# A change to a kernel

A Trainium2 kernel in Tile for eight cores. Each change is traced through the code before it is run; then its result is given, and at the end why.

## The inputs

From the reference program:

~~~python
D_MODEL = 1024
BATCH = 1
SEQ = 2048
DEPTH = 2
CHUNK = 64
N_EVEN = (DEPTH + 1) // 2
N_ODD = DEPTH // 2
A_WIDTH = D_MODEL // 2
A_HEAD_DIM = 128
A_HEADS = A_WIDTH // A_HEAD_DIM
A_SUB = 8
A_NSUB = CHUNK // A_SUB
B_WIDTH = D_MODEL // 2
B_HEAD_DIM = 64
B_HEADS = B_WIDTH // B_HEAD_DIM
B_DECAY_LORA = 64
B_ICL_LORA = 64
B_VRES_LORA = 32
C_WIDTH = D_MODEL
C_BLOCKS = 4
C_BLOCK_DIM = C_WIDTH // C_BLOCKS
C_CONV = 4
C_POW = 8.0
EVEN_SPLITS = (A_WIDTH, 2 * A_WIDTH, 3 * A_WIDTH, 4 * A_WIDTH, 4 * A_WIDTH + B_WIDTH, 4 * A_WIDTH + 2 * B_WIDTH, 4 * A_WIDTH + 3 * B_WIDTH, 4 * A_WIDTH + 4 * B_WIDTH)
EVEN_COLS = 4 * A_WIDTH + 5 * B_WIDTH
ODD_COLS = 2 * C_WIDTH
DEEPNORM_ALPHA = (2.0 * DEPTH) ** 0.25
DEEPNORM_BETA = (8.0 * DEPTH) ** -0.25
LN_EPS = 1e-5
RMS_EPS = 1e-6
B_GN_EPS = B_HEAD_DIM * 1e-5
kernel_name = 'hybrid_hgrn2_rwkv7_rglru_deepnorm_encoder'
_first_inputs = setup_float32
_narrow_inputs = setup_float32
~~~

The reference program's inputs, by name, type and shape, before any split over the cores:

~~~text
x: bfloat16 [1, 2048, 1024]
c: bfloat16 [1, 1024]
ada_w: bfloat16 [2, 1024, 3072]
ada_b: bfloat16 [2, 3072]
ln_g: bfloat16 [2, 1024]
ln_b: bfloat16 [2, 1024]
ev_w_in: bfloat16 [1, 1024, 4608]
ev_w_out: bfloat16 [1, 1024, 1024]
a_lb_logits: bfloat16 [1, 512]
a_norm_g: bfloat16 [1, 512]
b_mu: bfloat16 [1, 5, 512]
b_w0: bfloat16 [1, 512]
b_w1: bfloat16 [1, 512, 64]
b_w2: bfloat16 [1, 64, 512]
b_a0: bfloat16 [1, 512]
b_a1: bfloat16 [1, 512, 64]
b_a2: bfloat16 [1, 64, 512]
b_kk: bfloat16 [1, 512]
b_ka: bfloat16 [1, 512]
b_rk: bfloat16 [1, 8, 64]
b_gn_g: bfloat16 [1, 512]
b_gn_b: bfloat16 [1, 512]
b_vmu: bfloat16 [0, 512]
b_v0: bfloat16 [0, 512]
b_v1: bfloat16 [0, 512, 32]
b_v2: bfloat16 [0, 32, 512]
od_w_in: bfloat16 [1, 1024, 2048]
od_conv_w: bfloat16 [1, 4, 1024]
od_conv_b: bfloat16 [1, 1024]
od_wa: bfloat16 [1, 4, 256, 256]
od_ba: bfloat16 [1, 4, 256]
od_wx: bfloat16 [1, 4, 256, 256]
od_bx: bfloat16 [1, 4, 256]
od_lam: bfloat16 [1, 1024]
od_w_out: bfloat16 [1, 1024, 1024]
~~~

## The kernel

This version passes the check below. Parts that the changes do not touch are left out, as marked.

~~~python
import ml_dtypes
import numpy as np
import concourse.bass as bass
from concourse import mybir
ACT = mybir.ActivationFunctionType
ALU = mybir.AluOpType
AX = mybir.AxisListType
BF = mybir.dt.bfloat16
F32 = mybir.dt.float32
U16 = mybir.dt.uint16
GROUPS = [list(range(8))]
SQRT2 = 2.0 ** 0.5
EXPM05 = float(np.exp(-0.5))
LEVELS_A = (1, 2, 4, 8, 16)
# ... lines 15 to 21 stand in the diff
    eye = (p == f).astype(np.float32)
    strict = (p < f).astype(np.float32)
    incl = (p <= f).astype(np.float32)
    bd = ((p // 64) == (f // 64)).astype(np.float32)
    bd2 = ((p // 64) == np.arange(2)[None, :]).astype(np.float32)
    eye64 = ((p % 64) == np.arange(64)[None, :]).astype(np.float32)
    c16 = np.concatenate([eye, strict, incl, strict, incl, bd, bd2, eye64], 1)
    ma = []
    s, t = p % 32, np.arange(32)[None, :]
    ma.append(s == t)
    for m in LEVELS_A:
        ma.append(((s // m) % 2 == 0) & (t // m == s // m + 1))
    mb, mbt = [], []
    for m in LEVELS_B:
        up = ((p // m) % 2 == 0) & (f // m == p // m + 1)
        mb.append(up)
        pass
    cu = np.concatenate(ma + mb, 1).astype(np.uint16)
    cf = np.concatenate([eye, np.tile((np.arange(8) % 2)[None, :], (128, 1))], 1).astype(np.float32)
    return c16.astype(ml_dtypes.bfloat16), cu, cf
def kernel(tc, ins, outs):
    nc = tc.nc
    V, S, G, T = nc.vector, nc.scalar, nc.gpsimd, nc.tensor
    pid = nc.partition_id()
    head = pid // 2
    par = pid % 2
    c16n, cun, cfn = _constants()
    def tt(out, a, b, op=ALU.mult, e=None):
        (e or V).tensor_tensor(out=out, in0=a, in1=b, op=op)
    def ts(out, a, s1, s2=None, op0=ALU.mult, op1=ALU.add, e=None):
        if s2 is None:
            (e or V).tensor_scalar(out=out, in0=a, scalar1=s1, scalar2=None, op0=op0)
        else:
            (e or V).tensor_scalar(out=out, in0=a, scalar1=s1, scalar2=s2, op0=op0, op1=op1)
    def stt(out, a, s, b, op0=ALU.mult, op1=ALU.add):
        V.scalar_tensor_tensor(out=out, in0=a, scalar=s, in1=b, op0=op0, op1=op1)
    def act(out, a, f, bias=None, scale=None):
        kw = {}
        if bias is not None:
            kw["bias"] = bias
        if scale is not None:
            kw["scale"] = scale
        S.activation(out=out, in_=a, func=f, **kw)
# ... lines 65 to 71 stand in the diff
                for d in shape[1:]:
                    n *= d
                if n <= 1024:
                    return sp.tile(list(shape), dt, name=name)
                for sz, bufs in CLS:
                    if n <= sz:
                        flat = sp.tile([128, sz // 2], BF, name=name, tag=f"c{sz}", bufs=bufs)
                        v = flat[0:shape[0], 0:n // 2]
                        if dt != BF:
                            v = v.bitcast(dt)
                        if len(shape) > 2:
                            nm = "abcdef"[:len(shape) - 1]
                            v = v.rearrange("p (" + " ".join(nm) + ") -> p " + " ".join(nm), **{a: d for a, d in zip(nm, shape[1:])})
# ... lines 85 to 169 stand in the diff
        epsc = cp.tile([128, 3], F32, name="epsc")
# ... lines 171 to 183 stand in the diff
                    T.matmul(pm[:, i:i + 1], lhsT=ada[:, l, k, 128 * i:128 * i + 128], rhs=cond[:, k:k + 1], start=(k == 0), stop=(k == 7))
            mo = cp.tile([128, 4], F32, name=f"mo{l}")
            V.memset(mo[:, 3:4], 0.0)
            tt(mo[:, 0:3], pm[:, 0:3], adab[:, l, :], ALU.add)
            me = cp.tile([128, 8, 4], F32, name=f"me{l}")
            with tc.collective(replica_groups=GROUPS, shared_outs=[me[:]], sems=1) as cc:
                inc = cc.remote_dma_broadcast_einops(me[:], mo[:], remote_sem=cc.sems[0], repeat="R p f -> S p R f")
                cc.wait_inc(cc.sems[0], inc, acquire=[me[:]])
# ... lines 192 to 227 stand in the diff
            for m in range(2):
                for k in range(8):
                    T.matmul(pzz[:, m, :], lhsT=wz[:, k, 128 * (2 * mh + m):128 * (2 * mh + m) + 128], rhs=hTo[:, k].rearrange("p c t -> p (c t)"),
                             start=(k == 0), stop=(k == 7))
            act(zT[:, 2 * mh:2 * mh + 2, :], pzz[:], ACT.Copy)
        php = sml(shape=(128, 2, 256))
        for j in range(2):
            for m in range(4):
                T.matmul(php[:, j, :], lhsT=wl1[:, j, m].rearrange("p q n -> p (q n)"), rhs=zT[:, m, :], start=(m == 0), stop=(m == 3))
        hp = st([128, 2, 2, 128], name="hp")
        V.tensor_copy(out=hp[:].rearrange("p j c t -> p j (c t)"), in_=php[:])
        hall = st([128, 8, 2, 2, 128], name="hall")
        with tc.collective(replica_groups=GROUPS, shared_outs=[hall[:]], sems=1) as cc:
# ... lines 241 to 257 stand in the diff
                for i, q in enumerate(grp):
                    for k in range(8):
                        T.matmul(PH[64:128, i:i + 1], lhsT=wB[:, k, q, :], rhs=H[k // 2][:, 7, k % 2, 0, 127:128], start=(k == 0), stop=(k == 7))
            for i, q in enumerate(grp):
                if q < 3:
                    u = st([128, 1032], name=f"U{q}")
# ... lines 264 to 278 stand in the diff
        for q in range(3):
            tmp = sb.tile([128, 1024], BF, name="lerp_t", tag="lerp_t")
            o = st([128, 1024], name=f"lp{q}")
            ts(tmp[:], U[q][:, 0:1024], vf[:, q:q + 1])
            stt(o[:], U[q][:, 1:1025], om[:, q:q + 1], tmp[:])
            rkv.append(o)
# ... lines 285 to 287 left out
        for c in range(2):
            tt(hid[:, c, :, 1:128], h5[:, 0, c, :, 1:128], h5[:, 1, c, :, 0:127], ALU.add)
            tt(hid[:, c, 1:8, 0:1], h5[:, 0, c, 1:8, 0:1], h5[:, 1, c, 0:7, 127:128], ALU.add)
        tt(hid[:, 1, 0, 0:1], h5[:, 0, 1, 0, 0:1], h5[:, 1, 0, 7, 127:128], ALU.add)
        V.tensor_copy(out=hid[:, 0, 0, 0:1], in_=h5[:, 0, 0, 0, 0:1])
        hidf = hid[:].rearrange("p c r t -> p (c r t)")
        act(hidf[0:64, :], hidf[0:64, :], ACT.Tanh)
        half = cp.tile([128, 4], F32, name="half")
        ts(half[:, 0:2], vf[:, 3:5], 0.5)
        ts(half[:, 2:3], vf[:, 6:7], 0.5)
        ts(half[:, 3:4], vf[:, 6:7], -0.5, 1.0)
        nkk = cp.tile([128, 1], F32, name="nkk")
        ts(nkk[:], vf[:, 5:6], -1.0)
        tha = st([128, 1024], F32, name="tha")
        ld = st([128, 1024], F32, name="ld")
        for q, (dst, hc) in enumerate(((ld, 0), (tha, 1))):
            pl = big()
            for n in range(2):
                for c in range(2):
                    T.matmul(pl[64 * c:64 * c + 64, 512 * n:512 * n + 512], lhsT=lo2[64 * q:64 * q + 64, :],
# ... lines 308 to 316 left out
        V.tensor_tensor_scan(out=Bcf, data0=rst[:].rearrange("p j t -> p (j t)"), data1=ld[:], initial=0.0, op0=ALU.mult, op1=ALU.add)
        cm = cp.tile([128, 8], F32, name="cm")
        V.tensor_copy(out=cm[:], in_=Bc[:, :, 63])
# ... lines 320 to 366 left out
        for jh in range(2):
            pt = sml(BF, (128, 4, 2, 128))
            for j in range(4):
                sl = slice(128 * (4 * jh + j), 128 * (4 * jh + j) + 128)
# ... lines 371 to 375 left out
        for j4 in range(4):
            pt = sml(BF, (128, 2, 3, 128))
            for jj in range(2):
                j = 2 * j4 + jj
                T.transpose(pt[:, jj, 0, :], AR[:, j, 0, :], ident)
                T.transpose(pt[:, jj, 1, :], Bt[:, j, :], ident)
                T.transpose(pt[:, jj, 2, :], Kt[:, j, :], ident)
            V.tensor_copy(out=RW[:, 2 * j4:2 * j4 + 2, :, 0, :], in_=pt[:, :, 0, :].rearrange("p j (c n) -> p j c n", c=2))
            act(TBK[:, 2 * j4:2 * j4 + 2].rearrange("p j q c n -> p j q (c n)"), pt[:, :, 1:3, :], ACT.Copy)
        pbn = sml(shape=(128, 8, 2))
        for j in range(8):
            T.matmul(pbn[:, j, :], lhsT=bon[:, 128 * j:128 * j + 128], rhs=bd2, start=True, stop=True)
        bs = cp.tile([128, 8, 2], F32, name="bs")
        V.tensor_copy(out=bs[:], in_=pbn[:])
        SC = st([128, 8, 2, 4, 128], name="SC")
        for j in range(8):
            for c in range(2):
                ps = sml(shape=(128, 4, 128))
                pr = slice(64 * c, 64 * c + 64)
                T.matmul(ps[:, 0:2, :], lhsT=Bt[pr, j, :], rhs=AR[pr, j], start=True, stop=True)
                T.matmul(ps[:, 2:4, :], lhsT=Kt[pr, j, :], rhs=AR[pr, j], start=True, stop=True)
                tt(SC[:, j, c], ps[:], mask4)
        for c in range(2):
            pv = sml(shape=(128, 8, 64))
            for j in range(8):
                T.matmul(pv[:, j, :], lhsT=SC[:, j, c, 2, :], rhs=VG[:, j, 0, c, :], start=True, stop=True)
            act(RW[:, :, c, 1, :], pv[:], ACT.Copy)
        Y = st([128, 16, 128], name="Y")
        X = st([128, 16, 128], name="X")
        Q = st([128, 16, 128], name="Q")
# ... lines 406 to 411 stand in the diff
            px = sml(BF, (128, 4, 128))
# ... lines 413 to 434 stand in the diff
            pw = sml(shape=(128, 4, 128))
            for i in range(4):
                T.matmul(pw[:, i, :], lhsT=Y[:, 4 * g + i, :], rhs=RWf[:, 4 * g + i, :], start=True, stop=True)
            act(WZ[:, 4 * g:4 * g + 4].rearrange("p j q n -> p j (q n)"), pw[:], ACT.Copy)
        GT = st([128, 8, 64], name="GT")
        GH = st([128, 8, 64], F32, name="GH")
        pg = sml(shape=(128, 8, 64))
# ... lines 442 to 444 left out
        tt(GT[:], pg[:], eye64.unsqueeze(1).broadcast_to([128, 8, 64]), ALU.add)
        ph = sml(shape=(128, 8, 64))
# ... lines 447 to 450 left out
        tt(GH[:], ph[:], gs_[:].unsqueeze(2).broadcast_to([128, 8, 64]))
        Rh = st([128, 8, 128], name="Rh")
        for jh in range(2):
            pr_ = sml(shape=(128, 4, 128))
# ... lines 455 to 458 left out
            tt(Rh[:, 4 * jh:4 * jh + 4, :], pr_[:], AR[:, 4 * jh:4 * jh + 4, 1, :], ALU.add)
        Sall = st([128, 8, 64], name="Sall")
        G.memset(Sall[0:64, 0, :], 0.0)
# ... lines 462 to 466 left out
        for c in range(2):
            py = big(shape=(128, 8, 64))
# ... lines 469 to 488 left out
        V.tensor_reduce(out=s1[:], in_=Yb[:], axis=AX.X, op=ALU.add)
        V.tensor_reduce(out=s2[:], in_=Ysq[:], axis=AX.X, op=ALU.add)
        ts(s1[:], s1[:], 1.0 / 64)
        ts(s2[:], s2[:], 1.0 / 64)
        m2 = cp.tile([128, 2, 8], F32, name="m2")
        tt(m2[:], s1[:], s1[:])
        tt(s2[:], s2[:], m2[:], ALU.subtract)
        act(s2[:], s2[:], ACT.Ln, bias=epsc[:, 0:1])
        act(s2[:], s2[:], ACT.Exp, scale=-0.5)
        yn = st([128, 2, 8, 64], name="yn")
        def bc(t):
            return t[:].unsqueeze(3).broadcast_to([128, 2, 8, 64])
        tt(Yb[:], Yb[:], bc(s1), ALU.subtract)
        tt(yn[:], Yb[:], bc(s2))
        tt(yn[:], yn[:], gnb[:, 0, :].unsqueeze(1).unsqueeze(1).broadcast_to([128, 2, 8, 64]))
        tt(yn[:], yn[:], gnb[:, 1, :].unsqueeze(1).unsqueeze(1).broadcast_to([128, 2, 8, 64]), ALU.add)
        bv = st([128, 2, 8, 64], name="bv")
        tt(bv[:], VG[:, :, 0].rearrange("p j c n -> p c j n"), bs[:].rearrange("p j c -> p c j").unsqueeze(3).broadcast_to([128, 2, 8, 64]))
        tt(yn[:], yn[:], bv[:], ALU.add)
        tt(SBb[:].rearrange("p j c n -> p c j n"), yn[:], VG[:, :, 1].rearrange("p j c n -> p c j n"))
        qh = st([128, 8, 128], name="qh")
        q0 = st([128, 8, 128], name="q0")
        khA = st([128, 8, 128], name="khA")
        fA = st([128, 1024], F32, name="fA")
        pq_ = big()
        pf_ = big()
# ... lines 515 to 521 stand in the diff
        for n in range(2):
            sl = slice(512 * n, 512 * n + 512)
            act(fA[:, sl], pf_[:, sl], ACT.Tanh, scale=0.5)
            act(q0f[:, sl], pq_[:, sl], ACT.Copy)
        ts(khf, fA[:], -0.5, 0.5)
        ts(fA[:], fA[:], 0.5, 0.5)
        tt(qhf, q0f, fA[:])
        iA = st([128, 8, 128], name="iA")
        gA = st([128, 8, 128], name="gA")
        gAt = st([128, 8, 128], F32, name="gAt")
        for rh in range(4):
# ... lines 533 to 539 stand in the diff
            act(gAt[:, rl], pi[:, :, 1, :], ACT.Tanh, scale=0.5)
            stt(gA[:, rl], gAt[:, rl], 1.0, pi[:, :, 1, :], op0=ALU.add, op1=ALU.mult)
        tt(gA[:], gA[:], ang[:].unsqueeze(1).broadcast_to([128, 8, 128]))
        DGb = st([128, 8, 32], name="DGb")
        G.memset(DGb[:], 0.0)
        PT = st([128, 8, 128], name="PT")
        G.memset(PT[:], 0.0)
        def dscore(kk_, qq_, mask):
            pd = sml(shape=(128, 8, 32))
# ... lines 549 to 551 left out
            V.copy_predicated(out=DGb[:], mask=mask.unsqueeze(1).broadcast_to([128, 8, 32]), data=pd[:])
        dscore(khA, q0, mA[0])
        D = fA[:]
        poff = big(shape=(128, 8, 128))
        for li, m in enumerate((1, 2, 4, 8, 16, 32, 64)):
# ... lines 557 to 564 left out
            Dv = D.rearrange("p (n two) -> p n two", two=2)
            q4 = qhf.rearrange("p (n two m) -> p n two m", two=2, m=m)
            k4 = khf.rearrange("p (n two m) -> p n two m", two=2, m=m)
# ... lines 568 to 572 left out
        V.tensor_copy(out=PT[0:64, :, 64:128], in_=poff[0:64, :, 64:128])
        V.tensor_copy(out=PT[0:32, :, 32:64], in_=poff[0:32, :, 32:64])
        V.tensor_copy(out=PT[64:96, :, 96:128], in_=poff[64:96, :, 96:128])
# ... lines 576 to 590 left out
        V.tensor_copy(out=flag[:], in_=cf[:, bass.ds(pid + 128, 1)])
        V.tensor_copy(out=cD[:, 0:1], in_=flag[:])
        for r in range(8):
            stt(SL[:, r + 1, :], SL[:, r, :], D[:, r:r + 1], pds[:, r, :])
            tt(cD[:, r + 1:r + 2], cD[:, r:r + 1], D[:, r:r + 1])
        sfin = st([128, 128], name="sfin")
        V.tensor_copy(out=sfin[:], in_=SL[:, 8, :])
        sall = st([128, 8, 128], name="sall")
        with tc.collective(replica_groups=GROUPS, shared_outs=[sall[:]], sems=1) as cc:
            inc = cc.remote_dma_broadcast_einops(sall[:], sfin[:], remote_sem=cc.sems[0], repeat="R p f -> S p R f")
            cc.wait_inc(cc.sems[0], inc, acquire=[sall[:]])
        sin = st([128, 128], F32, name="sin")
        V.tensor_copy(out=sin[:], in_=sall[:, bass.ds(head * 2, 1), :].rearrange("p r n -> p (r n)"))
        STt = st([128, 8, 128], name="STt")
        for r in range(8):
            stt(STt[:, r, :], sin[:], cD[:, r:r + 1], SL[:, r, :])
        po = big(shape=(128, 8, 128))
# ... lines 608 to 612 left out
            act(osq[:, 4 * n:4 * n + 4], po[:, 4 * n:4 * n + 4], ACT.Square)
        os_ = cp.tile([128, 8], F32, name="os_")
        V.tensor_reduce(out=os_[:], in_=osq[:], axis=AX.X, op=ALU.add)
        act(os_[:], os_[:], ACT.Ln, scale=1.0 / 128, bias=epsc[:, 1:2])
        act(os_[:], os_[:], ACT.Exp, scale=-0.5)
# ... lines 618 to 623 stand in the diff
            inc = cc.remote_dma_broadcast_einops(RCb[:], SBb[:], remote_sem=cc.sems[0], rearrange="R p S c f -> S p c R f")
            cc.wait_inc(cc.sems[0], inc, acquire=[RCb[:]])
# ... lines 626 to 646 stand in the diff
            for c in range(2):
                py = big()
                for n in range(2):
                    sl = slice(512 * n, 512 * n + 512)
                    T.matmul(py[:, sl], lhsT=ident, rhs=xin[:, c, sl], start=True, stop=False)
                    for k in range(8):
                        T.matmul(py[:, sl], lhsT=mix(k, c), rhs=wo[l][:, k, sl], start=False, stop=(k == 7))
                    V.bn_stats(out=st6[:, c, n, :], in_=py[:, sl])
                V.bn_aggr(out=mv[:, c, :], in_=st6[:, c].rearrange("p a b -> p (a b)"))
                act(mv[:, c, 1:2], mv[:, c, 1:2], ACT.Ln, bias=epsc[:, 2:3])
                act(mv[:, c, 1:2], mv[:, c, 1:2], ACT.Exp, scale=-0.5)
                ts(xn[:, c, :], py[:], mv[:, c, 0:1], mv[:, c, 1:2], op0=ALU.subtract, op1=ALU.mult)
        mixT = st([128, 8, 2, 128], name="mixT")
        for kh_ in range(2):
            pt = sml(BF, (128, 4, 2, 128))
            for kk in range(4):
                for c in range(2):
                    if kh_ == 0:
                        src = RCa[:, 2 * kk + c, :]
                        T.transpose(pt[:, kk, c, :], src, ident)
                    else:
                        src = RCb[:, c, 2 * kk:2 * kk + 2, :].rearrange("p r f -> p (r f)")
                        T.transpose(pt[:, kk, c, :], src, ident)
# ... lines 670 to 678 stand in the diff
        tt(a1[:, 1, :], a1[:, 1, :], mods[1][:, 0:8], ALU.add)
        h1 = st([128, 8, 2, 128], name="h1")
        for kh_ in range(2):
            pt = sml(BF, (128, 4, 2, 128))
            for kk in range(4):
                for c in range(2):
                    T.transpose(pt[:, kk, c, :], xn0[:, c, 128 * (4 * kh_ + kk):128 * (4 * kh_ + kk) + 128], ident)
            for kk in range(4):
                k = 4 * kh_ + kk
                if kk % 2:
                    act(h1[:, k], pt[:, kk], ACT.Identity, scale=a1[:, 0, k:k + 1], bias=a1[:, 1, k:k + 1])
                else:
                    ts(h1[:, k], pt[:, kk], a1[:, 0, k:k + 1], a1[:, 1, k:k + 1])
        x1 = st([128, 2, 1024], name="x1")
        tt(x1[:], xn0[:], lnr[:, 0, 0, :].unsqueeze(1).broadcast_to([128, 2, 1024]), e=G)
        tt(x1[:], x1[:], lnr[:, 0, 1, :].unsqueeze(1).broadcast_to([128, 2, 1024]), ALU.add, e=G)
        XC = st([128, 8, 2, 132], name="XC")
        tail = st([128, 8, 2, 3], name="tail")
        def proj1(m0, pt):
            for mm in range(4):
                m = m0 + mm
                for k in range(8):
                    T.matmul(pt[:, mm, :], lhsT=w1[m // 8][:, k, 128 * (m % 8):128 * (m % 8) + 128], rhs=h1[:, k].rearrange("p c t -> p (c t)"), start=(k == 0), stop=(k == 7))
        for mq in range(2):
            pt = big(shape=(128, 4, 256))
            proj1(4 * mq, pt)
            act(XC[:, 4 * mq:4 * mq + 4, :, 3:131], pt[:].rearrange("p m (c t) -> p m c t", c=2), ACT.Copy)
        V.tensor_copy(out=tail[:], in_=XC[:, :, :, 128:131])
        tr = st([128, 8, 48], name="tr")
        with tc.collective(replica_groups=GROUPS, shared_outs=[tr[:]], sems=1) as cc:
            inc = cc.remote_dma_broadcast_einops(tr[:], tail[:].rearrange("p m c f -> p (m c f)"), remote_sem=cc.sems[0], repeat="R p f -> S p R f")
            cc.wait_inc(cc.sems[0], inc, acquire=[tr[:]])
        HL = st([128, 17, 8, 3], name="HL")
        G.memset(HL[:, 0], 0.0)
# ... lines 713 to 715 left out
        for c in range(2):
            V.tensor_copy(out=XC[:, :, c, 0:3], in_=HL[:, bass.ds(pid + 8 * c, 1)].rearrange("p r m f -> p (r m) f"))
        g1t = st([128, 8, 256], name="g1t")
        sg = st([128, 8, 256], name="sg")
        for mq in range(2):
            pt = big(shape=(128, 4, 256))
            proj1(8 + 4 * mq, pt)
# ... lines 723 to 747 stand in the diff
            for m_ in range(2):
                m = 2 * mp + m_
                for kk in range(4):
                    T.matmul(pc[:, m_], lhsT=DW[:, m, kk, :], rhs=XC[:, m, :, kk:kk + 128], start=(kk == 0), stop=(kk == 3))
            for m_ in range(2):
                m = 2 * mp + m_
                ts(xcb[:, m, :], pc[:, m_].rearrange("p c t -> p (c t)"), cvf[:, 4, m:m + 1], op0=ALU.add)
        thg = st([128, 2, 8, 256], F32, name="thg")
        for g in range(4):
            for i in range(2):
                pgt = sml(shape=(128, 2, 256))
                for mo in range(2):
                    for mi in range(2):
                        T.matmul(pgt[:, mo, :], lhsT=wg[:, i, 2 * g + mi, 128 * mo:128 * mo + 128], rhs=xcb[:, 2 * g + mi, :], start=(mi == 0), stop=(mi == 1))
                for mo in range(2):
                    m = 2 * g + mo
                    act(thg[:, i, m, :], pgt[:, mo, :], ACT.Tanh, scale=0.5, bias=hb[:, i, m:m + 1])
        avT = st([128, 2, 8, 256], F32, name="avT")
        av, Tt = avT[:, 0], avT[:, 1]
        for m in range(8):
            act(Tt[:, m, :], thg[:, 0, m, :], ACT.Tanh, scale=sp4[:, m:m + 1], bias=sp4[:, m:m + 1])
            act(av[:, m, :], thg[:, 0, m, :], ACT.Exp, scale=nsp4[:, m:m + 1], bias=nsp4[:, m:m + 1])
# ... lines 770 to 773 left out
        stt(Tt[:], a2[:], 1.0, Tt[:], op0=ALU.add, op1=ALU.mult)
        act(Tt[:], Tt[:], ACT.Sqrt, scale=0.25)
# ... lines 776 to 780 left out
        V.tensor_copy(out=as_[:], in_=a4[:, :, :, 0])
# ... lines 782 to 785 left out
        V.tensor_tensor_scan(out=flat(hs), data0=flat(av), data1=flat(uu), initial=0.0, op0=ALU.mult, op1=ALU.add)
        cxo = cp.tile([128, 8, 2, 2], F32, name="cxo")
        ssum = cp.tile([128, 8, 2], F32, name="ssum")
        V.tensor_reduce(out=ssum[:], in_=thg[:, 0].rearrange("p m (c t) -> p m c t", c=2), axis=AX.X, op=ALU.add)
# ... lines 790 to 792 left out
        V.tensor_copy(out=cxo[:, :, :, 1], in_=h4[:, :, :, 127])
        cxa = cp.tile([128, 8, 32], F32, name="cxa")
        with tc.collective(replica_groups=GROUPS, shared_outs=[cxa[:]], sems=1) as cc:
            inc = cc.remote_dma_broadcast_einops(cxa[:], cxo[:].rearrange("p m c q -> p (m c q)"), remote_sem=cc.sems[0], repeat="R p f -> S p R f")
            cc.wait_inc(cc.sems[0], inc, acquire=[cxa[:]])
# ... lines 798 to 806 left out
        V.tensor_tensor_scan(out=PHo[:].rearrange("p m s -> p (m s)"), data0=CAH[:, 0].rearrange("p m c r -> p (m c r)"),
                             data1=CAH[:, 1].rearrange("p m c r -> p (m c r)"), initial=0.0, op0=ALU.mult, op1=ALU.add)
        V.tensor_copy(out=PHs[:, :, 1:17], in_=PHo[:])
# ... lines 810 to 814 left out
        V.tensor_tensor_scan(out=flat(hs), data0=flat(av), data1=flat(uu), initial=0.0, op0=ALU.mult, op1=ALU.add)
# ... lines 816 to 819 left out
        OA = [cp.tile([128, 8, 1024], BF, name=f"OA{c}") for c in range(2)]
        od = outs[0][0].rearrange("(c r p) d -> p c r d", c=2, p=128)
        for c in range(2):
            tt(xn1[:, c, :], xn1[:, c, :], lnr[:, 1, 0, :])
            tt(xn1[:, c, :], xn1[:, c, :], lnr[:, 1, 1, :], ALU.add)
            with tc.collective(replica_groups=GROUPS, shared_outs=[OA[c][:]], sems=1) as cc:
                inc = cc.remote_dma_broadcast_einops(OA[c][:], xn1[:, c, :], remote_sem=cc.sems[0], repeat="R p f -> S p R f")
                cc.wait_inc(cc.sems[0], inc, acquire=[OA[c][:]])
            for hh in range(2):
                nc.sync.dma_start(out=od[:, c, 4 * hh:4 * hh + 4, :], in_=OA[c][:, 4 * hh:4 * hh + 4, :])
~~~

## The check

Each version is built for the chip and then run in the instruction-level simulator with its race detector on. The run must end, and the outputs must be finite and agree with the reference within bounds. A version can fail by a data race, a semaphore race, a deadlock, NaN or inf, wrong values, a read of memory that it has not written, or a refusal by the build. The simulator fills memory that was never written with NaN and refuses most reads of bytes that still belong to an earlier tile. Tile gives a tile its slot at its first write; tiles of one tag take their slots in the order in which the code first writes them, while other ready work may be reordered; a deadlock over slots is found when the kernel is built.

## Change 1, to the kernel above

~~~diff
--- before.py
+++ after.py
@@ -15,7 +15,10 @@
 LEVELS_B = (1, 2, 4, 8, 16, 32, 64)
 def input_shard_spec():
     ax = ("core_a", "core_b", "hbm")
-    return {"ada_w": (None, None, ax), "ada_b": (None, ax)}
+    r = {"ada_w": (None, None, ax), "ada_b": (None, ax), "b_rk": (None, ax, None), "b_w2": (None, None, ax), "b_a2": (None, None, ax)}
+    for nm in ("b_w0", "b_a0", "b_kk", "b_ka", "b_gn_g", "b_gn_b"):
+        r[nm] = (None, ax)
+    return r
 def _constants():
     p = np.arange(128)[:, None]
     f = np.arange(128)[None, :]
@@ -65,7 +68,7 @@
     from contextlib import ExitStack
     with ExitStack() as es:
         sp = es.enter_context(tc.sbuf_pool(name="sp", bufs=1))
-        CLS = [(2112, 14), (4224, 10), (8192, 4), (16384, 5)]
+        CLS = [(2112, 21), (4224, 10), (8192, 4), (16384, 5)]
         class Pool:
             def tile(self, shape, dt, name=None, tag=None):
                 n = 4 if dt == F32 else 2
@@ -85,85 +88,57 @@
                         return v
                 raise ValueError((name, n))
         cp = sb = Pool()
-        pb = es.enter_context(tc.psum_pool(name="pb", bufs=3))
-        pz = es.enter_context(tc.psum_pool(name="pz", bufs=2))
+        pb = es.enter_context(tc.psum_pool(name="pb", bufs=2))
+        pz = es.enter_context(tc.psum_pool(name="pz", bufs=4))
         def big(dt=F32, shape=(128, 1024)):
             return pb.tile(list(shape), dt, name="big", tag="big")
         def sml(dt=F32, shape=(128, 512)):
             return pz.tile(list(shape), dt, name="sml", tag="sml")
         def st(shape, dt=BF, name="t"):
             return sb.tile(list(shape), dt, name=name)
-        def row(apx):
-            return apx.rearrange("(k p) -> p k", p=128)
-        cT = cp.tile([128, 8], BF, name="cT")
-        nc.sync.dma_start(out=cT[:], in_=row(ins["c"][0]))
+        ld_ = nc.sync.dma_start
+        cI = cp.tile([128, 128], BF, name="cI")
+        c16 = cp.tile([128, c16n.shape[1] - 128], BF, name="c16")
+        ld_(out=cI[:], in_=nc.inline_tensor(np.ascontiguousarray(c16n[:, 0:128]), name="cid")[:])
+        SM1 = cp.tile([22, 128], BF, name="SM1")
+        ld_(out=SM1[0:8, :], in_=ins["c"][0].rearrange("(k p) -> k p", p=128))
+        ld_(out=SM1[8:14, :], in_=ins["ada_b"].rearrange("l (g p) -> (l g) p", p=128))
+        ld_(out=SM1[14:22, :], in_=ins["b_mu"][0][3:5].rearrange("q (m p) -> (q m) p", p=128))
         ada = cp.tile([128, 2, 8, 384], BF, name="ada")
-        adab = cp.tile([128, 2, 3], BF, name="adab")
-        nc.scalar.dma_start(out=ada[:, 0], in_=ins["ada_w"][0].rearrange("(k p) n -> p k n", p=128))
-        nc.sync.dma_start(out=adab[:], in_=ins["ada_b"].rearrange("l (g p) -> p l g", p=128))
+        ld_(out=ada[:, 0], in_=ins["ada_w"][0].rearrange("(k p) n -> p k n", p=128))
         xo = cp.tile([128, 2, 1024], BF, name="xo")
         xs = ins["x"][0].rearrange("(c r p) d -> p c r d", p=128, c=2)
-        c16 = cp.tile([128, c16n.shape[1]], BF, name="c16")
-        c16d = nc.inline_tensor(c16n, name="c16d")
-        nc.sync.dma_start(out=c16[:], in_=c16d[:])
         for c in range(2):
-            nc.sync.dma_start(out=xo[:, c, :], in_=xs[:, c, bass.ds(pid, 1), :].rearrange("p r d -> p (r d)"))
+            ld_(out=xo[:, c, :], in_=xs[:, c, bass.ds(pid, 1), :].rearrange("p r d -> p (r d)"))
         ev = ins["ev_w_in"][0].rearrange("(k p) n -> p k n", p=128)
         wz = cp.tile([128, 8, 512], BF, name="wz")
-        nc.scalar.dma_start(out=wz[:], in_=ev[:, :, 3584:4096])
+        ld_(out=wz[:], in_=ev[:, :, 3584:4096])
         wl = cp.tile([128, 4, 2, 64], BF, name="wl")
-        nc.scalar.dma_start(out=wl[:, :, 0, :], in_=ins["b_w1"][0].rearrange("(m p) n -> p m n", p=128))
-        nc.scalar.dma_start(out=wl[:, :, 1, :], in_=ins["b_a1"][0].rearrange("(m p) n -> p m n", p=128))
-        muz = cp.tile([128, 2, 4], BF, name="muz")
-        for q in range(2):
-            nc.sync.dma_start(out=muz[:, q, :], in_=ins["b_mu"][0][3 + q].rearrange("(m p) -> p m", p=128))
+        ld_(out=wl[:, :, 0, :], in_=ins["b_w1"][0].rearrange("(m p) n -> p m n", p=128))
+        ld_(out=wl[:, :, 1, :], in_=ins["b_a1"][0].rearrange("(m p) n -> p m n", p=128))
         wB = cp.tile([128, 8, 4, 64], BF, name="wB")
         evB = [ev[:, :, o:o + 512] for o in (2048, 2560, 3072, 4096)]
         for q in range(4):
-            nc.sync.dma_start(out=wB[:, :, q, :], in_=evB[q][:, :, bass.ds(pid * 64, 64)])
-        wA = cp.tile([128, 8, 4, 128], BF, name="wA")
-        evA = ev[:, :, 0:2048].rearrange("p k (q n) -> p k q n", q=4)
-        for q in range(4):
-            nc.scalar.dma_start(out=wA[:, :, q, :], in_=evA[:, :, q, bass.ds(head * 128, 128)])
+            ld_(out=wB[:, :, q, :], in_=evB[q][:, :, bass.ds(pid * 64, 64)])
+        VR = cp.tile([8, 2, 64], BF, name="VR")
+        for c in range(2):
+            ld_(out=VR[0:3, c, :], in_=ins["b_mu"][0][0:3, bass.ds(pid * 64, 64)])
+            for i, nm in enumerate(("b_w0", "b_a0", "b_kk", "b_ka")):
+                ld_(out=VR[3 + i:4 + i, c, :], in_=ins[nm][:, :])
+            ld_(out=VR[7:8, c, :], in_=ins["b_rk"][0])
         lo2 = cp.tile([128, 64], BF, name="lo2")
-        nc.sync.dma_start(out=lo2[0:64, :], in_=ins["b_w2"][0][:, bass.ds(pid * 64, 64)])
-        nc.sync.dma_start(out=lo2[64:128, :], in_=ins["b_a2"][0][:, bass.ds(pid * 64, 64)])
-        vv = cp.tile([128, 8], BF, name="vv")
-        srcs = [ins["b_mu"][0][0], ins["b_mu"][0][1], ins["b_mu"][0][2], ins["b_w0"][0], ins["b_a0"][0], ins["b_kk"][0], ins["b_ka"][0],
-                ins["b_rk"][0].rearrange("h n -> (h n)")]
-        for i, sx in enumerate(srcs):
-            for c in range(2):
-                nc.sync.dma_start(out=vv[64 * c:64 * c + 64, i:i + 1], in_=sx[bass.ds(pid * 64, 64)].unsqueeze(1))
-        gnb = cp.tile([128, 2, 64], BF, name="gnb")
-        for i, nm in enumerate(("b_gn_g", "b_gn_b")):
-            nc.sync.dma_start(out=gnb[:, i, :], in_=ins[nm][0][bass.ds(pid * 64, 64)].unsqueeze(0).broadcast_to([128, 64]))
-        ang = cp.tile([128, 128], BF, name="ang")
-        nc.sync.dma_start(out=ang[:], in_=ins["a_norm_g"][0][bass.ds(head * 128, 128)].unsqueeze(0).broadcast_to([128, 128]))
+        ld_(out=lo2[0:64, :], in_=ins["b_w2"][0])
+        ld_(out=lo2[64:128, :], in_=ins["b_a2"][0])
+        ld_(out=c16[:], in_=nc.inline_tensor(np.ascontiguousarray(c16n[:, 128:]), name="c16d")[:])
+        cf = cp.tile([128, cfn.shape[1]], F32, name="cf")
+        ld_(out=cf[:], in_=nc.inline_tensor(cfn, name="cfd")[:])
         cu = cp.tile([128, cun.shape[1]], U16, name="cu")
-        cud = nc.inline_tensor(cun, name="cud")
-        nc.sync.dma_start(out=cu[:], in_=cud[:])
-        cf = cp.tile([128, cfn.shape[1]], F32, name="cf")
-        cfd = nc.inline_tensor(cfn, name="cfd")
-        nc.sync.dma_start(out=cf[:], in_=cfd[:])
-        nc.scalar.dma_start(out=ada[:, 1], in_=ins["ada_w"][1].rearrange("(k p) n -> p k n", p=128))
-        wo = [None, None]
-        wo[0] = cp.tile([128, 8, 1024], BF, name="wo0")
-        nc.scalar.dma_start(out=wo[0][:], in_=ins["ev_w_out"][0].rearrange("(k p) n -> p k n", p=128))
-        cv = cp.tile([128, 10, 8], BF, name="cv")
-        for i in range(4):
-            nc.sync.dma_start(out=cv[:, i, :], in_=row(ins["od_conv_w"][0][i]))
-        for i, apx in enumerate((ins["od_conv_b"][0], ins["od_ba"][0].rearrange("g n -> (g n)"), ins["od_bx"][0].rearrange("g n -> (g n)"),
-                                 ins["od_lam"][0], ins["ln_g"][0], ins["ln_b"][0])):
-            nc.sync.dma_start(out=cv[:, 4 + i, :], in_=row(apx))
-        lnr = cp.tile([128, 2, 2, 1024], BF, name="lnr")
-        for l in range(2):
-            for i, nm in enumerate(("ln_g", "ln_b")):
-                nc.sync.dma_start(out=lnr[:, l, i, :], in_=ins[nm][l].unsqueeze(0).broadcast_to([128, 1024]))
-        ident = c16[:, 0:128]
-        mask4 = c16[:, 128:640].rearrange("p (a b) -> p a b", a=4)
-        bdones = c16[:, 640:768]
-        bd2 = c16[:, 768:770]
-        eye64 = c16[:, 770:834]
+        ld_(out=cu[:], in_=nc.inline_tensor(cun, name="cud")[:])
+        ident = cI[:]
+        mask4 = c16[:, 0:512].rearrange("p (a b) -> p a b", a=4)
+        bdones = c16[:, 512:640]
+        bd2 = c16[:, 640:642]
+        eye64 = c16[:, 642:706]
         mA = [cu[:, 32 * i:32 * i + 32] for i in range(6)]
         mB = [cu[:, 192 + 128 * i:192 + 128 * i + 128] for i in range(7)]
         identf = cf[:, 0:128]
@@ -171,13 +146,20 @@
         G.memset(epsc[:, 0:1], 64e-5)
         G.memset(epsc[:, 1:2], 1e-6)
         G.memset(epsc[:, 2:3], 0.5e-5)
+        psm = sml(BF, (128, 32))
+        T.transpose(psm[:, 0:22], SM1[:], ident[0:22, 0:22])
+        sm1 = cp.tile([128, 22], BF, name="sm1")
+        V.tensor_copy(out=sm1[:], in_=psm[:, 0:22])
+        cT = sm1[:, 0:8]
+        adab = sm1[:, 8:14].rearrange("p (l g) -> p l g", l=2)
+        muz = sm1[:, 14:22].rearrange("p (q m) -> p q m", q=2)
         cth = cp.tile([128, 8], F32, name="cth")
         cond = cp.tile([128, 8], BF, name="cond")
-        act(cth[:], cT[:], ACT.Tanh, scale=0.5)
-        stt(cth[:], cth[:], 1.0, cT[:], op0=ALU.add, op1=ALU.mult)
+        act(cth[:], cT, ACT.Tanh, scale=0.5)
+        stt(cth[:], cth[:], 1.0, cT, op0=ALU.add, op1=ALU.mult)
         ts(cond[:], cth[:], 0.5)
-        mods = []
-        for l in range(2):
+        mods = [None, None]
+        def modulation(l):
             pm = sml(shape=(128, 4))
             for i in range(3):
                 for k in range(8):
@@ -192,36 +174,34 @@
             md = cp.tile([128, 24], F32, name=f"md{l}")
             V.tensor_copy(out=md[:].rearrange("p (r i) -> p r i", i=3), in_=me[:, :, 0:3])
             ts(md[:, 8:24], md[:, 8:24], 1.0, op0=ALU.add)
-            mods.append(md)
-            if l == 0:
-                hTo = cp.tile([128, 8, 2, 128], BF, name="hTo")
-                for h in range(2):
-                    px = sml(BF, (128, 4, 2, 128))
-                    for kk in range(4):
-                        for c in range(2):
-                            T.transpose(px[:, kk, c, :], xo[:, c, 128 * (4 * h + kk):128 * (4 * h + kk) + 128], ident)
-                    for kk in range(4):
-                        k = 4 * h + kk
-                        if kk % 2:
-                            act(hTo[:, k], px[:, kk], ACT.Identity, scale=md[:, 8 + k:9 + k], bias=md[:, k:k + 1])
-                        else:
-                            ts(hTo[:, k], px[:, kk], md[:, 8 + k:9 + k], md[:, k:k + 1])
-                HH = [cp.tile([128, 2, 8, 2, 2, 128], BF, name=f"H{q}") for q in range(2)]
-                H = [HH[q // 2][:, q % 2] for q in range(4)]
-                with tc.collective(replica_groups=GROUPS, shared_outs=[h[:] for h in H], sems=4) as cc:
-                    for q in range(4):
-                        inc = cc.remote_dma_broadcast_einops(
-                            H[q][:].rearrange("p r k c t -> p r (k c t)"), hTo[:, 2 * q:2 * q + 2].rearrange("p k c t -> p (k c t)"),
-                            remote_sem=cc.sems[q], repeat="R p f -> S p R f")
-                        cc.wait_inc(cc.sems[q], inc, acquire=[H[q][:]])
-        hA = cp.tile([128, 8, 8, 128], BF, name="hA")
-        for q in range(4):
-            for kk in range(2):
-                nc.gpsimd.dma_start(out=hA[:, 2 * q + kk], in_=H[q][:, :, kk, bass.ds(par, 1), :].rearrange("p r c t -> p r (c t)"))
+            mods[l] = md
+            return md
+        md = modulation(0)
+        hTo = cp.tile([128, 8, 2, 128], BF, name="hTo")
+        pxs = []
+        for h in range(2):
+            px = sml(BF, (128, 4, 2, 128))
+            for kk in range(4):
+                for c in range(2):
+                    T.transpose(px[:, kk, c, :], xo[:, c, 128 * (4 * h + kk):128 * (4 * h + kk) + 128], ident)
+            for kk in range(4):
+                k = 4 * h + kk
+                if kk % 2:
+                    act(hTo[:, k], px[:, kk], ACT.Identity, scale=md[:, 8 + k:9 + k], bias=md[:, k:k + 1])
+                else:
+                    ts(hTo[:, k], px[:, kk], md[:, 8 + k:9 + k], md[:, k:k + 1])
+        HH = [cp.tile([128, 2, 8, 2, 2, 128], BF, name=f"H{q}") for q in range(2)]
+        H = [HH[q // 2][:, q % 2] for q in range(4)]
+        with tc.collective(replica_groups=GROUPS, shared_outs=[h[:] for h in H], sems=4) as cc:
+            for q in range(4):
+                inc = cc.remote_dma_broadcast_einops(
+                    H[q][:].rearrange("p r k c t -> p r (k c t)"), hTo[:, 2 * q:2 * q + 2].rearrange("p k c t -> p (k c t)"),
+                    remote_sem=cc.sems[q], repeat="R p f -> S p R f")
+                cc.wait_inc(cc.sems[q], inc, acquire=[H[q][:]])
         wl1 = cp.tile([128, 2, 4, 2, 64], BF, name="wl1")
         for q in range(2):
-            tt(wl1[:, 1, :, q, :], wl[:, :, q, :], muz[:, q, :].unsqueeze(2).broadcast_to([128, 4, 64]), e=G)
-            tt(wl1[:, 0, :, q, :], wl[:, :, q, :], wl1[:, 1, :, q, :], ALU.subtract, e=G)
+            tt(wl1[:, 1, :, q, :], wl[:, :, q, :], muz[:, q, :].unsqueeze(2).broadcast_to([128, 4, 64]))
+            tt(wl1[:, 0, :, q, :], wl[:, :, q, :], wl1[:, 1, :, q, :], ALU.subtract)
         zT = st([128, 4, 256], name="zT")
         for mh in range(2):
             pzz = sml(shape=(128, 2, 256))
@@ -241,17 +221,48 @@
             inc = cc.remote_dma_broadcast_einops(hall[:].rearrange("p r j c t -> p r (j c t)"), hp[:].rearrange("p j c t -> p (j c t)"),
                                                  remote_sem=cc.sems[0], repeat="R p f -> S p R f")
             cc.wait_inc(cc.sems[0], inc, acquire=[hall[:]])
+        wA = cp.tile([128, 8, 4, 128], BF, name="wA")
+        gnb = cp.tile([128, 2, 64], BF, name="gnb")
+        ang = cp.tile([128, 128], BF, name="ang")
+        SM2 = cp.tile([80, 128], BF, name="SM2")
+        wo = [cp.tile([128, 8, 1024], BF, name="wo0"), None]
+        lnr = cp.tile([128, 2, 2, 1024], BF, name="lnr")
+        V.tensor_copy(out=wA[0:1, 0, 0, 0:1], in_=H[0][0:1, 0, 0, 0, 0:1])
+        evA = ev[:, :, 0:2048].rearrange("p k (q n) -> p k q n", q=4)
+        with tc.manual_schedule(engines={mybir.EngineType.SP}):
+            for q in range(4):
+                ld_(out=wA[:, :, q, :], in_=evA[:, :, q, bass.ds(head * 128, 128)])
+            ld_(out=ada[:, 1], in_=ins["ada_w"][1].rearrange("(k p) n -> p k n", p=128))
+            for i, nm in enumerate(("b_gn_g", "b_gn_b")):
+                ld_(out=gnb[:, i, :], in_=ins[nm][0].unsqueeze(0).broadcast_to([128, 64]))
+            ld_(out=ang[:], in_=ins["a_norm_g"][0][bass.ds(head * 128, 128)].unsqueeze(0).broadcast_to([128, 128]))
+            ld_(out=SM2[0:32, :], in_=ins["od_conv_w"][0].rearrange("i (k p) -> (i k) p", p=128))
+            for i, apx in enumerate((ins["od_conv_b"][0], ins["od_ba"][0].rearrange("g n -> (g n)"), ins["od_bx"][0].rearrange("g n -> (g n)"),
+                                     ins["od_lam"][0], ins["ln_g"][0], ins["ln_b"][0])):
+                ld_(out=SM2[32 + 8 * i:40 + 8 * i, :], in_=apx.rearrange("(k p) -> k p", p=128))
+            ld_(out=wo[0][:], in_=ins["ev_w_out"][0].rearrange("(k p) n -> p k n", p=128))
+            for l in range(2):
+                for i, nm in enumerate(("ln_g", "ln_b")):
+                    ld_(out=lnr[:, l, i, :], in_=ins[nm][l].unsqueeze(0).broadcast_to([128, 1024]))
+        psv = sml(BF, (128, 8))
+        T.transpose(psv[:], VR[:].rearrange("r c n -> r (c n)"), ident[0:8, 0:8])
         U = []
         vf = cp.tile([128, 8], F32, name="vf")
-        V.tensor_copy(out=vf[:], in_=vv[:])
+        V.tensor_copy(out=vf[:], in_=psv[:])
         for grp in ((0, 1, 2), (3,)):
-            P = [big() for _ in grp]
+            P = []
+            for q in grp:
+                if q == 2:
+                    P.append([sml()[:], sml()[:]])
+                else:
+                    b_ = big()
+                    P.append([b_[:, 0:512], b_[:, 512:1024]])
             PH = None
             for k in range(8):
                 for i, q in enumerate(grp):
                     for n in range(2):
                         for c in range(2):
-                            T.matmul(P[i][64 * c:64 * c + 64, 512 * n:512 * n + 512], lhsT=wB[:, k, q, :],
+                            T.matmul(P[i][n][64 * c:64 * c + 64, :], lhsT=wB[:, k, q, :],
                                      rhs=H[k // 2][:, 4 * n:4 * n + 4, k % 2, c, :], start=(k == 0), stop=(k == 7))
             if grp[0] == 0:
                 PH = sml(shape=(128, 4))
@@ -264,15 +275,15 @@
                     G.memset(u[0:64, 0:1], 0.0)
                     V.tensor_copy(out=u[64:128, 0:1], in_=PH[64:128, i:i + 1])
                     for n in range(2):
-                        act(u[:, 1 + 512 * n:513 + 512 * n], P[i][:, 512 * n:512 * n + 512], ACT.Copy)
+                        act(u[:, 1 + 512 * n:513 + 512 * n], P[i][n], ACT.Copy)
                     U.append(u)
                 else:
                     gth = st([128, 1024], F32, name="gth")
                     gB = st([128, 1024], name="gB")
                     for n in range(2):
                         sl = slice(512 * n, 512 * n + 512)
-                        act(gth[:, sl], P[i][:, sl], ACT.Tanh, scale=0.5)
-                        stt(gB[:, sl], gth[:, sl], 1.0, P[i][:, sl], op0=ALU.add, op1=ALU.mult)
+                        act(gth[:, sl], P[i][n], ACT.Tanh, scale=0.5)
+                        stt(gB[:, sl], gth[:, sl], 1.0, P[i][n], op0=ALU.add, op1=ALU.mult)
         om = cp.tile([128, 3], F32, name="om")
         ts(om[:], vf[:, 0:3], -1.0, 1.0)
         rkv = []
@@ -406,6 +417,7 @@
         SCf = SC[:].rearrange("p j c q t -> p (j c) q t")
         idb = ident.unsqueeze(1).broadcast_to([128, 16, 128])
         G.tensor_copy(out=Y[:], in_=idb)
+        G.memset(Q[:], 0.0)
         for g in range(4):
             gl = slice(4 * g, 4 * g + 4)
             V.copy_predicated(out=Y[:, gl], mask=mB[0].unsqueeze(1).broadcast_to([128, 4, 128]), data=SCf[:, gl, 0, :])
@@ -413,22 +425,31 @@
             for i in range(4):
                 T.transpose(px[:, i, :], Y[:, 4 * g + i, :], ident)
             act(X[:, gl], px[:], ACT.Copy)
+        def halves(t, m, odd):
+            return t.rearrange("p (b two m) -> p b two m", two=2, m=m)[:, :, odd, :]
+        def halves4(t, m, odd):
+            return t.rearrange("p g (b two m) -> p g b two m", two=2, m=m)[:, :, :, odd, :]
         for lv in range(1, 7):
+            m = LEVELS_B[lv]
             for g in range(4):
                 gl = slice(4 * g, 4 * g + 4)
-                pq = sml(shape=(128, 4, 128))
+                pq = sml(shape=(128, 4, 64 // m, m))
                 for i in range(4):
-                    T.matmul(pq[:, i, :], lhsT=SCf[:, 4 * g + i, 0, :], rhs=X[:, 4 * g + i, :], start=True, stop=True)
-                act(Q[:, gl], pq[:], ACT.Copy)
-                py = sml(shape=(128, 4, 128))
+                    T.matmul(pq[:, i], lhsT=SCf[:, 4 * g + i, 0, :], rhs=halves(X[:, 4 * g + i, :], m, 0), start=True, stop=True)
+                act(halves4(Q[:, gl], m, 0), pq[:], ACT.Copy)
+                py = sml(shape=(128, 4, 64 // m, m))
                 for i in range(4):
-                    T.matmul(py[:, i, :], lhsT=Q[:, 4 * g + i, :], rhs=Y[:, 4 * g + i, :], start=True, stop=True)
-                V.copy_predicated(out=Y[:, gl], mask=mB[lv].unsqueeze(1).broadcast_to([128, 4, 128]), data=py[:])
+                    T.matmul(py[:, i], lhsT=Q[:, 4 * g + i, :], rhs=halves(Y[:, 4 * g + i, :], m, 1), start=True, stop=True)
+                V.copy_predicated(out=halves4(Y[:, gl], m, 1), mask=halves(mB[lv], m, 1).unsqueeze(1).broadcast_to([128, 4, 64 // m, m]), data=py[:])
                 if lv < 6:
-                    px = sml(BF, (128, 4, 128))
+                    m2 = 2 * m
+                    px = sml(shape=(128, 4, 64 // m2, m2))
                     for i in range(4):
-                        T.transpose(px[:, i, :], Y[:, 4 * g + i, :], ident)
-                    act(X[:, gl], px[:], ACT.Copy)
+                        T.matmul(px[:, i], lhsT=Y[:, 4 * g + i, :], rhs=halves(ident, m2, 0), start=True, stop=True)
+                    if g % 2:
+                        V.tensor_copy(out=halves4(X[:, gl], m2, 0), in_=px[:])
+                    else:
+                        act(halves4(X[:, gl], m2, 0), px[:], ACT.Copy)
         WZ = st([128, 16, 2, 64], name="WZ")
         RWf = RW[:].rearrange("p j c q n -> p (j c) (q n)")
         for g in range(4):
@@ -515,7 +536,7 @@
         for qi, pp in ((0, pq_), (1, pf_)):
             for k in range(8):
                 for n in range(2):
-                    T.matmul(pp[:, 512 * n:512 * n + 512], lhsT=wA[:, k, qi, :], rhs=hA[:, k, 4 * n:4 * n + 4, :], start=(k == 0), stop=(k == 7))
+                    T.matmul(pp[:, 512 * n:512 * n + 512], lhsT=wA[:, k, qi, :], rhs=H[k // 2][:, 4 * n:4 * n + 4, k % 2, bass.ds(par, 1), :].rearrange("p r c t -> p r (c t)"), start=(k == 0), stop=(k == 7))
         q0f = q0[:].rearrange("p r t -> p (r t)")
         khf = khA[:].rearrange("p r t -> p (r t)")
         qhf = qh[:].rearrange("p r t -> p (r t)")
@@ -533,7 +554,7 @@
             pi = sml(shape=(128, 2, 2, 128))
             for r in range(2):
                 for k in range(8):
-                    T.matmul(pi[:, r].rearrange("p q n -> p (q n)"), lhsT=hA[:, k, 2 * rh + r, :], rhs=wA[:, k, 2:4, :].rearrange("p q n -> p (q n)"),
+                    T.matmul(pi[:, r].rearrange("p q n -> p (q n)"), lhsT=H[k // 2][:, 2 * rh + r, k % 2, bass.ds(par, 1), :].rearrange("p c t -> p (c t)"), rhs=wA[:, k, 2:4, :].rearrange("p q n -> p (q n)"),
                              start=(k == 0), stop=(k == 7))
             rl = slice(2 * rh, 2 * rh + 2)
             V.tensor_copy(out=iA[:, rl], in_=pi[:, :, 0, :])
@@ -618,6 +639,56 @@
         on = st([128, 8, 128], name="on")
         tt(on[:], po[:], os_[:].unsqueeze(2).broadcast_to([128, 8, 128]))
         tt(SBa[:], on[:], gA[:])
+        modulation(1)
+        psc = sml(BF, (128, 80))
+        T.transpose(psc[:], SM2[:], ident[0:80, 0:80])
+        cvf = cp.tile([128, 10, 8], F32, name="cvf")
+        V.tensor_copy(out=cvf[:].rearrange("p a b -> p (a b)"), in_=psc[:])
+        cv = cvf
+        for l in range(1):
+            gb = big()
+            for k in range(8):
+                T.matmul(gb[:, 128 * k:128 * k + 128], lhsT=mods[l][:, 16 + k:17 + k].broadcast_to([128, 128]), rhs=identf, start=True, stop=True)
+            GBt = st([128, 1024], name="GBt")
+            ts(GBt[:], gb[:], 0.5 / SQRT2)
+            for k in range(8):
+                tt(wo[l][:, k, :], wo[l][:, k, :], GBt[:], e=G)
+        DW = st([128, 8, 4, 128], name="DW")
+        for kk in range(4):
+            for mh in range(2):
+                ml = slice(4 * mh, 4 * mh + 4)
+                tt(DW[:, ml, kk, :], ident.unsqueeze(1).broadcast_to([128, 4, 128]), cvf[:, kk, ml].unsqueeze(2).broadcast_to([128, 4, 128]), e=G)
+        hb = cp.tile([128, 2, 8], F32, name="hb")
+        ts(hb[:], cvf[:, 5:7, :], 0.5)
+        sp4 = cp.tile([128, 8], F32, name="sp4")
+        sa = cp.tile([128, 8], F32, name="sa")
+        nsp4 = cp.tile([128, 8], F32, name="nsp4")
+        ts(sa[:], cvf[:, 7, :], -1.0)
+        tt(sa[:], sa[:], cvf[:, 7, :], ALU.min)
+        act(sa[:], sa[:], ACT.Exp)
+        act(sa[:], sa[:], ACT.Ln, bias=1.0)
+        ts(sp4[:], cvf[:, 7, :], -1.0, 0.0, op1=ALU.max)
+        tt(sp4[:], sp4[:], sa[:], ALU.add)
+        ts(nsp4[:], sp4[:], -4.0)
+        ts(sp4[:], sp4[:], 4.0)
+        w1 = []
+        for i in range(2):
+            w = cp.tile([128, 8, 1024], BF, name=f"w1{i}")
+            nc.sync.dma_start(out=w[:], in_=ins["od_w_in"][0].rearrange("(k p) n -> p k n", p=128)[:, :, 1024 * i:1024 * i + 1024])
+            w1.append(w)
+        wo[1] = cp.tile([128, 8, 1024], BF, name="wo1")
+        nc.sync.dma_start(out=wo[1][:], in_=ins["od_w_out"][0].rearrange("(k p) n -> p k n", p=128))
+        wg = cp.tile([128, 2, 8, 256], BF, name="wg")
+        for i, nm in enumerate(("od_wa", "od_wx")):
+            nc.sync.dma_start(out=wg[:, i], in_=ins[nm][0].rearrange("g (m p) n -> p (g m) n", p=128))
+        for l in range(1, 2):
+            gb = big()
+            for k in range(8):
+                T.matmul(gb[:, 128 * k:128 * k + 128], lhsT=mods[l][:, 16 + k:17 + k].broadcast_to([128, 128]), rhs=identf, start=True, stop=True)
+            GBt = st([128, 1024], name="GBt")
+            ts(GBt[:], gb[:], 0.5 / SQRT2)
+            for k in range(8):
+                tt(wo[l][:, k, :], wo[l][:, k, :], GBt[:], e=G)
         RCa = cp.tile([128, 8, 128], BF, name="RCa")
         RCb = cp.tile([128, 2, 8, 64], BF, name="RCb")
         with tc.collective(replica_groups=GROUPS, shared_outs=[RCb[:]], sems=1) as cc:
@@ -626,21 +697,6 @@
         with tc.collective(replica_groups=GROUPS, shared_outs=[RCa[:]], sems=1) as cc:
             inc = cc.remote_dma_broadcast_einops(RCa[:], SBa[:], remote_sem=cc.sems[0], rearrange="R p S f -> S p R f")
             cc.wait_inc(cc.sems[0], inc, acquire=[RCa[:]])
-        w1 = []
-        for i in range(2):
-            w = cp.tile([128, 8, 1024], BF, name=f"w1{i}")
-            nc.sync.dma_start(out=w[:], in_=ins["od_w_in"][0].rearrange("(k p) n -> p k n", p=128)[:, :, 1024 * i:1024 * i + 1024])
-            w1.append(w)
-        wo[1] = cp.tile([128, 8, 1024], BF, name="wo1")
-        nc.sync.dma_start(out=wo[1][:], in_=ins["od_w_out"][0].rearrange("(k p) n -> p k n", p=128))
-        for l in range(2):
-            gb = big()
-            for k in range(8):
-                T.matmul(gb[:, 128 * k:128 * k + 128], lhsT=mods[l][:, 16 + k:17 + k].broadcast_to([128, 128]), rhs=identf, start=True, stop=True)
-            GBt = sb.tile([128, 1024], BF, name="GBt", tag="GBt")
-            ts(GBt[:], gb[:], 0.5 / SQRT2)
-            for k in range(8):
-                tt(wo[l][:, k, :], wo[l][:, k, :], GBt[:], e=G)
         def outproj_ln(mix, xin, l, xn):
             st6 = sb.tile([128, 2, 2, 6], F32, name="st6", tag="st6")
             mv = sb.tile([128, 2, 2], F32, name="mv", tag="mv")
@@ -670,9 +726,6 @@
             V.tensor_copy(out=mixT[:, 4 * kh_:4 * kh_ + 4], in_=pt[:])
         xn0 = st([128, 2, 1024], name="xn0")
         outproj_ln(lambda k, c: mixT[:, k, c, :], xo, 0, xn0)
-        wg = cp.tile([128, 2, 8, 256], BF, name="wg")
-        for i, nm in enumerate(("od_wa", "od_wx")):
-            nc.sync.dma_start(out=wg[:, i], in_=ins[nm][0].rearrange("g (m p) n -> p (g m) n", p=128))
         a1 = cp.tile([128, 2, 8], F32, name="a1")
         tt(a1[:, 0, :], cv[:, 8, :], mods[1][:, 8:16])
         tt(a1[:, 1, :], cv[:, 9, :], mods[1][:, 8:16])
@@ -723,25 +776,6 @@
             ml = slice(4 * mq, 4 * mq + 4)
             act(g1t[:, ml], pt[:], ACT.Tanh, scale=0.5)
             stt(sg[:, ml], g1t[:, ml], 1.0, pt[:], op0=ALU.add, op1=ALU.mult)
-        DW = st([128, 8, 4, 128], name="DW")
-        cvf = cp.tile([128, 10, 8], F32, name="cvf")
-        V.tensor_copy(out=cvf[:], in_=cv[:])
-        for m in range(8):
-            for kk in range(4):
-                ts(DW[:, m, kk, :], ident, cvf[:, kk, m:m + 1], e=G)
-        hb = cp.tile([128, 2, 8], F32, name="hb")
-        ts(hb[:], cvf[:, 5:7, :], 0.5)
-        sp4 = cp.tile([128, 8], F32, name="sp4")
-        sa = cp.tile([128, 8], F32, name="sa")
-        nsp4 = cp.tile([128, 8], F32, name="nsp4")
-        ts(sa[:], cvf[:, 7, :], -1.0)
-        tt(sa[:], sa[:], cvf[:, 7, :], ALU.min)
-        act(sa[:], sa[:], ACT.Exp)
-        act(sa[:], sa[:], ACT.Ln, bias=1.0)
-        ts(sp4[:], cvf[:, 7, :], -1.0, 0.0, op1=ALU.max)
-        tt(sp4[:], sp4[:], sa[:], ALU.add)
-        ts(nsp4[:], sp4[:], -4.0)
-        ts(sp4[:], sp4[:], 4.0)
         xcb = st([128, 8, 256], name="xcb")
         for mp in range(4):
             pc = sml(shape=(128, 2, 2, 128))
~~~

### Trace

1. Hunks in order.
 - Shard spec: nine more inputs are sharded (`b_rk`, `b_w2`, `b_a2` and six vectors).
 - `CLS`: class 2112 goes from 14 to 21 slots.
 - PSUM: `pb` 3→2, `pz` 2→4. Loads are rewritten onto SP, with row-major `SM1` and `VR`; `c16` is split into `cI` and `c16`.
 - `SM1` is transposed into `cT`, `adab`, `muz`. `modulation(l)` becomes a function. `hA` is removed.
 - After `hall`: `wA`, `gnb`, `ang`, `SM2`, `wo0`, `lnr` load under `manual_schedule`. `VR` is transposed into `vf`. P uses two `big` and two `sml`.
 - The inverse loop works on half columns, with `G.memset(Q[:], 0.0)`.
 - A-branch matmuls read `H` directly with `bass.ds(par, 1)`.
 - `modulation(1)`, `cvf`, `DW`, `w1`, `wo[1]`, `wg` and the `wo` scaling move before the RC collectives.

2. Shards. With 512 columns over eight cores, `ins["b_w0"][:, :]` is [1,64] and lands in `VR[3:4, c, :]`. `b_rk` [1,8,64] split on axis 1 makes `ins["b_rk"][0]` [1,64], which fits `VR[7:8, c, :]`. `b_w2` becomes [64,64], as `lo2[0:64, :]` needs. The rank order is that of `ada_w`, whose shards the `me` broadcast already stacks by rank. `b_mu` stays whole and is still sliced with `pid * 64`. Rows 0–2, 3–6 and 7 of `VR` are all written for both c.

3. Small transposes. SM1 rows: 8 + 6 + 8 = 22. `psm[:, 0:22]` is bf16 like the input, an even unit-step run, so the PSUM page's pairing rule for 2-byte transposes is met. `adab` splits as l=2, g=3, matching "(l g) p". `muz` splits as q=2, m=4. SM2: 32 + 6·8 = 80 rows; column a·8+b is viewed by `cvf` as [10,8], so `cvf[:, 4]` is the conv bias and `cvf[:, 8]` is `ln_g`, as in the old `cv`. `psv` column i is vector i, with partition 64c+n. Every row is written before its transpose.

4. Constants. Old offsets 128, 640, 768, 770 minus 128 give 0, 512, 640, 642, and the end is 706 = 834−128. `ident = cI[:]` is an AP with the same slices.

5. PSUM capacity: 2·2 banks + 4·1 = 8. In group (0,1,2), two `big` are live, plus `sml`,`sml` for q=2, then `PH`: three of four. `psv` is freed by `V.tensor_copy(out=vf[:], in_=psv[:])`. Group (3,) takes a `big` after U0's ACT copies, which depend on nothing later. `pq_` and `pf_` are two `big`, read by the `act` lines; `pi` is `sml`. `gb` comes after `po` is read by `on`. Bigs inside lines 308–366 and 576–590 are not shown, so only printed uses are settled. For q=2, c=0 and c=1 write different quadrants of one bank; the PSUM page in the Trainium skill makes their groups independent.

6. Inverse loop. With Y upper and X = Yᵀ, `pq` = (Y·SC)ᵀ and `py` = Y·SC·Y. Only rows in even blocks and columns in odd blocks are merged. For lv=1, m=2: tile (128,4,32,2), rhs X even blocks [128,32,2], written to Q's even columns. Do the odd columns of Q hold NaN? No: the memset covers them, and later they hold finite leftovers. They feed only `py` rows on odd blocks, where mask `(p // m) % 2 == 0` is zero.
 `py` uses odd columns of Y, and output and mask use odd halves too, so indices agree. `px` with m2=4 gives [s,f] = Y[f,s] for even blocks at width 4, exactly what lv=2 reads. Middle, lv=4: m=16, four blocks; m2=32 refreshes two. Last, lv=6: m=64, one block, no refresh. At lv=1, X is whole from the transposes. No columns are stale where read.

7. Operands there. `halves4` gives three free dims (4, 64/m, m) on ACT and VectorE, each with one PSUM input. Matmul width is 64 columns per i and 256 fp32 in all, inside one bank; each has `start=True, stop=True`, so nothing accumulates across clears. `px` is now fp32 from bf16 times identity, exact.

8. Direct H reads. `H[k // 2][:, 4n:4n+4, k % 2, ds(par,1), :]` is [128,4,1,128], flattened to [128,4,128]: the slice the removed gpsimd DMA copied. For `lhsT`, row `2*rh+r` gives [128,128]. Dynamic slices occur on other engines; for PE operands the Trainium skill gives no prohibition and no positive statement. That leaves a builder question, not an index fault.

9. Slots, class 16384: `ada`, H0, H1, `wo0`, `SC` fill five. `ada`'s last reader is `modulation(1)`, placed above. Both `w1` and `wo[1]` take three of the slots of `ada`, H0, H1, SC, all finished. `thg` takes the fourth; `avT` takes `wo0` after outproj 0. Class 8192: `wz`, `hall`, `wA`, `lnr`, then SL, DW and wg take released ones. The early DW leaves `lnr`, DW, wg and one free. No cycle is visible.

10. SP order. The V write into `wA[0:1, ...]` reads H and precedes the wA load, so later SP loads wait on the H collective, whose inputs were loaded earlier on SP. `ada[:, 1]` arrives before `modulation(1)` reads it. No load in that group is needed for H or `hall`.

11. SBUF bytes. Classes: 21·2112 = 44352; 10·4224 = 42240; 4·8192 = 32768; 5·16384 = 81920; sum 201280. Against 208 KiB = 212992, 11712 are left for tiles up to 1024 bytes. Visible small ones, padded to 32:
 - cI, SM1, VR, gnb, ang, SM2, sfin: 7·256 = 1792
 - wl, hp, cxa: 3072; cf 544; lo2 128; sin 512; DGb 512; tr 768; HL 832; cvf 320
 - mo 64, me 256, md 192, sm1 64, cth and cond 64, epsc 32
 - vf, om, half, nkk, cm 160; bs and the statistics 256
 - the rest (tail, hb, sp4/sa/nsp4, a1, st6, mv, cxo, ssum, flag, cD, os_) about 770

 The sum is near 10.3 KB. `CAH`, `PHo` and `PHs` are declared in left-out lines; at fp32 they would add roughly 2 KB, landing around the limit. The total cannot be formed exactly, nor is it shown whether all small tiles keep separate slots. A refusal for space remains possible.

12. Late block. `DW` on GpSimd multiplies SBUF `ident` by `cvf` broadcasts, with no PSUM operand; [128,4,128] matches `DW[:, ml, kk, :]`. `hb` and `sp4` read `cvf` after its copy. `wo` scaling reads `mods[0]` and `mods[1]`, both set. `a1` reads `cv = cvf`.

13. Weighing. Algebra, indices, PSUM banks and slot order close on printed lines. The open points are the SBUF total (step 11, a build refusal) and the PE dynamic operands. The riskiest new access is the read of the whole of Q after half-column writes, closed by `G.memset(Q[:], 0.0)` and the mask. The forecast is a pass, with space as the main doubt.

Verdict before the run: it passes the check (chance of passing: 66 in 100).

### Result

The version was refused by the build.

~~~text
ValueError: Not enough space for pool "sp" with 212.96875 kb per partition, max_allocated=0 in MemoryType.SB. There was 207.8740234375 kb per partition left
Pool allocated at kernel.py:83
~~~

## Trying a fix

Step 11's space doubt is the fault: pool "sp" wants 212.96875 kb, 218080 bytes, against 207.8740234375 kb left. At least 5217 bytes must go. `CLS` raised class 2112 from 14 to 21 slots; dropping three returns 6336 bytes and keeps four of the seven added slots.

~~~diff
--- before.py
+++ after.py
@@ -69,5 +69,5 @@
     with ExitStack() as es:
         sp = es.enter_context(tc.sbuf_pool(name="sp", bufs=1))
-        CLS = [(2112, 21), (4224, 10), (8192, 4), (16384, 5)]
+        CLS = [(2112, 18), (4224, 10), (8192, 4), (16384, 5)]
         class Pool:
             def tile(self, shape, dt, name=None, tag=None):
~~~

With 18 slots the pool needs 211744 bytes, 206.78125 kb, which leaves about 1.09 kb. The earlier kernel lived with 14 slots of this class, and the moved `GBt` tiles meet few live neighbours, so a deadlock over them is unlikely. The refusal may have hidden other faults: the dynamic `H` operands of the matmuls, or class 16384, where `ada`, both `HH` tiles, `wo0` and `SC` now fill all five slots. A pass is likelier than not. Chance of passing: 75 in 100.

The patched version passed the check.

The run confirms that 18 slots of class 2112 fit and meet the order of first writes; the dynamic `H` operands and the full class 16384 passed too. The patched version was not run on a chip. The patch cures the fault, since the reservation itself shrinks. It gives up three of the seven added slots. A class with idle slots might have served instead, untested.

## Why change 1 failed

The rule is a sum: `tag=f"c{sz}", bufs=bufs` reserves a class's slot size times its slots, however few tiles are live, and each separately named tile taking `if n <= 1024` has its own space under `bufs=1`. The small tiles come to 16800 bytes by subtraction. With 14 slots of the first class the pool was 14784 bytes smaller there, which protected it before the change.

On a chip. The build refuses this version, so no program exists and nothing reaches a chip.

The trace in hindsight. Step 11 looked in the right place and its class sum of 201280 is right, but its list of small tiles is short. It omits `GT = st([128, 8, 64], name="GT")` and `Sall = st([128, 8, 64], name="Sall")`. Each is 8 × 64 × 2 = 1024 bytes, so each passes `if n <= 1024` and takes its own space.

Its items sum to 10338; with these two, 12386, already above the 11712 it allowed. Its own further estimate failed too: 10338 plus "roughly 2 KB" for `CAH`, `PHo` and `PHs` is about 12.4 KB, also over, yet it wrote "around the limit". It then doubted that small tiles keep separate slots, although `return sp.tile(list(shape), dt, name=name)` passes on only the caller's name, with no shared tag, and the pool has one buffer.

The limit was also slightly generous: the build leaves 129 bytes less than 208 KiB. Step 13 ranked space as the main doubt and still forecast a pass. Its other doubt, the dynamic operands of the matmuls, did not come true: the patched version keeps them and passes.

To carry over. When a change raises the slot count of a tag, or adds small tiles, in a nearly full pool, multiply every class by its slots and add every separately named small tile, testing each shape against the size threshold in the allocator. If the partial sum already exceeds the budget, the unseen tiles can only make it worse.
